# A change to a kernel

A Trainium2 kernel in raw Bass. Each change is traced through the code before it is run; then its result is given, and at the end why.

## The inputs

From the reference program:

~~~python
D_MODEL = 2048
BATCH = 1
SEQ = 256
DEPTH = 1
D_MIX = D_MODEL
D_CONF = D_MIX // 2
D_SC = D_MIX - D_CONF
CONF_KERNEL = 31
SC_KERNEL = 3
D_IN_PROJ = 2 * D_CONF + 3 * D_SC
PEER_HEADS = 8
N_KEYS = 128
N_EXPERTS = N_KEYS * N_KEYS
D_KEY = 256
D_HALF = D_KEY // 2
TOPK_HALF = 16
TOPK = 16
TOKEN_BLOCK = 128
LN_EPS = 1e-5
DEEPNORM_ALPHA = (2.0 * DEPTH) ** 0.25
DEEPNORM_BETA = (8.0 * DEPTH) ** -0.25
kernel_name = 'hybrid_conformer_shortconv_peer_layer'
_drawn_inputs = setup_inputs
def setup_inputs(seed: int = 0) -> dict:
    key = jax.random.key(seed)
    ks = jax.random.split(key, 20)
    f32 = jnp.float32
    L = DEPTH
    def nrm(k, shape, scale):
        return jax.random.normal(k, shape, f32) * scale
    return {
        'x': jax.random.normal(ks[0], (BATCH, SEQ, D_MODEL), f32),
        'w_in': nrm(ks[1], (L, D_MODEL, D_IN_PROJ), D_MODEL ** -0.5),
        'b_in': nrm(ks[2], (L, D_IN_PROJ), 0.02),
        'conf_conv_w': nrm(ks[3], (L, CONF_KERNEL, D_CONF), CONF_KERNEL ** -0.5),
        'conf_conv_b': nrm(ks[4], (L, D_CONF), 0.02),
        'conf_ln_g': 1.0 + nrm(ks[5], (L, D_CONF), 0.02),
        'conf_ln_b': nrm(ks[6], (L, D_CONF), 0.02),
        'sc_conv_w': nrm(ks[7], (L, SC_KERNEL, D_SC), SC_KERNEL ** -0.5),
        'sc_conv_b': nrm(ks[8], (L, D_SC), 0.02),
        'w_out': nrm(ks[9], (L, D_MIX, D_MODEL), D_MIX ** -0.5 * DEEPNORM_BETA),
        'b_out': nrm(ks[10], (L, D_MODEL), 0.02),
        'ln1_g': 1.0 + nrm(ks[11], (L, D_MODEL), 0.02),
        'ln1_b': nrm(ks[12], (L, D_MODEL), 0.02),
        'w_q': nrm(ks[13], (L, D_MODEL, PEER_HEADS * D_KEY), D_MODEL ** -0.5),
        'sub_keys': nrm(ks[14], (L, PEER_HEADS, 2, N_KEYS, D_HALF), D_HALF ** -0.5),
        'peer_u': nrm(ks[15], (L, N_EXPERTS, D_MODEL), D_MODEL ** -0.5),
        'peer_v': nrm(ks[16], (L, N_EXPERTS, D_MODEL), DEEPNORM_BETA),
        'ln2_g': 1.0 + nrm(ks[17], (L, D_MODEL), 0.02),
        'ln2_b': nrm(ks[18], (L, D_MODEL), 0.02),
    }
def setup_inputs(seed=0):
    import zlib
    import numpy as np
    out = dict(_drawn_inputs(seed))
    spreads = {}
    factors = {'conf_ln_g': 2.901, 'conf_ln_b': 3.508, 'sc_conv_b': 2.734, 'ln2_g': 2.826, 'ln2_b': 2.842}
    for name, (base, spread) in spreads.items():
        noise = np.random.default_rng([zlib.crc32(name.encode()), seed]).standard_normal(out[name].shape)
        drawn = base * np.exp(spread * noise) if base else spread * noise
        out[name] = __import__('jax').numpy.asarray(drawn.astype(out[name].dtype))
    for name, factor in factors.items():
        out[name] = (out[name] * factor).astype(out[name].dtype)
    return out
~~~

## The kernel

This version passes the check below. Parts that the changes do not touch are left out, as marked.

~~~python
import concourse.bass as bass
from concourse import mybir
from contextlib import ExitStack
P = 128
T = 256
TB = T // P
D = 2048
KT = D // P
HALF = KT // 2
CONF_TILES = 8
SC_TILES = 8
TAPS = 31
SC_TAPS = 3
HEADS = 8
TOPK = 16
N_KEYS = 128
DCH = 512
# ... lines 18 to 41 stand in the diff
SPLIT = 4
LEAD = 3
# ... lines 44 to 47 left out
U_Q = U_OUT + NCH * HALF
U_UP = U_Q + 2 * 2 * HEADS
# ... lines 50 to 67 stand in the diff
    if g < G_LAST:
        return U_DOWN + 2 * NCH * g + 2 * j
# ... lines 70 to 80 left out
    before = U_DEEP // RAW if raw_slot(u) < RAW else 0
# ... lines 82 to 103 left out
def build(nc, x_t, x_nat, w_in, w_out, w_q, u_w, v_w, params, sub_keys, b_out, ln1_g, ln1_b, ln2_g, ln2_b, out):
# ... lines 105 to 107 left out
    f16 = mybir.dt.float16
    u32 = mybir.dt.uint32
    ALU = mybir.AluOpType
    ACT = mybir.ActivationFunctionType
    AX = mybir.AxisListType
    ds = bass.ds
    ctx = ExitStack()
    with ctx:
        def sb(name, shape, dt, where=ctx):
            return where.enter_context(nc.sbuf_tensor(name, shape, dt))
        def sem(name):
            return ctx.enter_context(nc.semaphore(name))
        raw = sb("raw", [P, RAW, HALF * P], f32)
        w_hi = [sb(f"w_hi{i}", [P, HALF * P], f32r) for i in range(SPLIT)]
        w_lo = [sb(f"w_lo{i}", [P, HALF * P], f32r) for i in range(SPLIT)]
        stats = sb("stats", [P, TB, NCH, 6], f32)
# ... lines 124 to 142 stand in the diff
        raw_late = sb("raw_late", [P, RAW_LATE, HALF * P], f32, down1)
        down1.close()
        xt_hi = sb("xt_hi", [P, KT, T], f32r)
        xt_lo = sb("xt_lo", [P, KT, T], f32r)
        early = ExitStack()
# ... lines 148 to 164 left out
        iota = sb("iota", [P, P], f32, early)
        ident = sb("ident", [P, P], f32, early)
        early.close()
        route = ExitStack()
# ... lines 169 to 174 left out
        hv = [sb(f"hv{i}", [P, TB, TOPK], f32, route) for i in range(2)]
        hidx = sb("hidx", [P, TB, 2 * HEADS, TOPK], u32, route)
        hidx_f = sb("hidx_f", [P, TB, 2 * HEADS, TOPK], f32, route)
        tv = sb("tv", [P, TB, HEADS, TOPK], f32, route)
        tci = sb("tci", [P, TB, HEADS, TOPK], u32, route)
# ... lines 180 to 189 stand in the diff
        acc = sb("acc", [P, TB, D], f32, x1_place)
        x1_place.close()
        down2 = ExitStack()
        res = sb("res", [P, TB, D], f32, down2)
# ... lines 194 to 206 left out
        hid = sb("hid", [P, N_KEYS, TD], f32)
# ... lines 208 to 211 left out
        stage = sb("stage", [P, STAGE, SPARSE], f32)
# ... lines 213 to 218 left out
        sp_act = sb("sp_act", [P, PICKS], f32)
        sp_coef = sb("sp_coef", [P, PICKS], f32)
        sp_tok = sb("sp_tok", [P, 2], f32)
        fold_f = sp_row[:, 0:2, :].rearrange("p a k -> p (a k)")
        fold = sb("fold", [P, P], f32r)
# ... lines 224 to 244 stand in the diff
        def v_bank(j, b):
            return bank[(2 + 2 * j + b) % 8]
# ... lines 247 to 258 left out
        iota_done = sem("iota_done")
# ... lines 260 to 293 left out
        s_copied = sem("s_copied")
        rt = sem("rt")
# ... lines 296 to 314 stand in the diff
        ln2_rstd = sem("ln2_rstd")
        neg_done = sem("neg_done")
# ... lines 317 to 322 left out
        sp_in = sem("sp_in")
        tok_done = sem("tok_done")
        sp_chain = sem("sp_chain")
        idx_done = sem("idx_done")
        stage_out = sem("stage_out")
        act_in = [sem(f"act_in{i}") for i in range(PICKS // PICKS_IN)]
# ... lines 329 to 344 left out
        PER_HEAD = 2 * 10 + 2 + 10
# ... lines 346 to 351 left out
        def _(sp):
            def load(u, src):
                if u >= RAW:
                    before = raw_before(u)
                    if before is None:
                        sp.wait_ge(used, USED0 + U_DOWN)
                    else:
                        wait_lo(sp, before, before)
                sp.dma_start(raw_of(u), src).then_inc(raw_in[raw_slot(u)], 16)
            def load_x(c):
                sp.dma_start(xt_raw[:, 4 * c:4 * c + 4, :], x_t[:, 4 * c:4 * c + 4, :]).then_inc(xt_in[c], 16)
# ... lines 363 to 370 left out
            def copy_unit(n):
                g, j, h = n // (2 * JOINED), n // 2 % JOINED, n % 2
                sp.dma_start(v_rows_of[:, 2 * g + h, :, j, :],
                             v_w[2 * NCH * g + 2 * j + h].rearrange("p (e c) -> p e c", c=DCH))\
# ... lines 375 to 383 stand in the diff
            stream(w_in, 0, RAW, 4 * RAW)
            sp.dma_start(acc[:, :, :], x_nat.rearrange("(b p) d -> p b d", p=P)).then_inc(xn_in, 16)
            stream(w_in, 0, 4 * RAW, 7 * RAW)
            sp.dma_start(bo[:, :], b_out.to_broadcast([P, D])).then_inc(bo_in, 16)
            stream(w_in, 0, 7 * RAW, 10 * RAW)
            sp.dma_start(keys[:, :], sub_keys).then_inc(keys_in, 16)
            stream(w_in, 0, 10 * RAW, U_OUT)
            stream(w_out, U_OUT, 0, U_Q - U_OUT)
            for dst, src in ((ln_g, ln1_g), (ln_b, ln1_b)):
                sp.dma_start(dst, src.to_broadcast([P, D])).then_inc(ln1_in, 16)
# ... lines 394 to 398 left out
            sp.wait_ge(x1_done, TB * NCH)
            sp.dma_start(x1_dram.rearrange("b p d -> p b d"), acc[:, :, :]).then_inc(x1_out, 16)
# ... lines 401 to 404 left out
            sp.wait_ge(x1_out, 16)
            sp.wait_ge(clo_done, 2 * 6)
            sp.dma_start(res[:, :, :], x1_dram.rearrange("b p d -> p b d")).then_inc(res_in, 16)
            stream(v_w, U_DOWN, 16 * RAW, 24 * RAW)
            sp.wait_ge(clo_done, 2 * 11)
            for dst, src in ((ln2g, ln2_g), (ln2b, ln2_b)):
                sp.dma_start(dst[:, :], src.to_broadcast([P, D])).then_inc(ln2_in, 16)
# ... lines 412 to 417 left out
            for n, (b, d) in enumerate(LN2_VECTOR):
                sp.wait_ge(fin, n + 1)
                sp.dma_start(out[b * P:(b + 1) * P, d * DCH:(d + 1) * DCH],
                             res[:, b, d * DCH:(d + 1) * DCH]).then_inc(out_done, 16)
            sp.wait_ge(out_done, 16 * NCH * TB)
        @block.gpsimd
        def _(pool):
# ... lines 425 to 432 stand in the diff
            nc.gpsimd.memset(scpad[:, 0:SC_TAPS - 1], 0.0).then_inc(pool_done, 1)
            pool.wait_ge(pool_done, 4)
            nc.gpsimd.affine_select(out=ident[:, :], in_=ident[:, :], compare_op=ALU.not_equal, fill=1.0,
                                    base=0, pattern=[[-1, P]], channel_multiplier=1).then_inc(pool_done, 1)
            def stream_rest(first, end):
                assert first % RAW == 0 and end % RAW == 0
                with pool.Fori(first // RAW, end // RAW) as i:
                    for s in range(RAW):
                        if not vector_takes(end - RAW + s):
                            pool.wait_ge(hi_done, RAW * i + s + 1)
                            nc.gpsimd.tensor_tensor(w_lo[s][:, :], raw[:, s, :], w_hi[s][:, :].bitcast(f32),
                                                    ALU.subtract).then_inc(lo_done[s], SPLIT)
            stream_rest(U_Q, U_UP)
            pool.wait_ge(x1_out, 16)
            nc.gpsimd.iota(sp_tok[:, 0:1], [[1, 1]], base=0, channel_multiplier=1,
                           allow_small_or_imprecise_dtypes=True).then_inc(tok_done, 1)
            nc.gpsimd.memset(fold_f, 0.0).then_inc(fold_made, 1)
            pool.wait_ge(fold_made, 1)
            nc.gpsimd.tensor_tensor(fold_f[:, 0:SPARSE], ident[:, 0:SPARSE], ident[:, SPARSE:P],
                                    ALU.add).then_inc(fold_made, 1)
# ... lines 453 to 455 left out
            def gather_rows(k):
# ... lines 457 to 460 left out
                nc.gpsimd.indirect_dma_start(
                    rows[k % ROWS][:, 0:JOINED * DCH], None, v_rows,
                    bass.IndirectOffsetOnAxis(sp_idx[:, 1, k:k + 1], 0)).then_inc(rows_in[k % ROWS], 16)
                nc.gpsimd.indirect_dma_start(
                    rows[k % ROWS][:, JOINED * DCH:D], None, v_ends,
                    bass.IndirectOffsetOnAxis(sp_idx[:, 2, k:k + 1], 0)).then_inc(rows_in[k % ROWS], 16)
            def gather_acts(first, end):
                for k in range(first, end):
# ... lines 469 to 476 stand in the diff
                gather_rows(k)
            pool.wait_ge(stage_out, 16 * (N_KEYS // STORED))
# ... lines 479 to 484 left out
            pool.wait_ge(picked_done, PICKS)
            nc.gpsimd.dma_start(rows[2][P - SPARSE:P, :], picked[0:SPARSE, :]).then_inc(half_in, 16)
            pool.wait_ge(ln2_in, 32)
            for n, (b, d) in enumerate(LN2_POOL):
                sl = slice(d * DCH, (d + 1) * DCH)
                pool.wait_ge(normed, 2 * n + 2)
                nc.gpsimd.tensor_tensor(res[:, b, sl], res[:, b, sl], ln2g[:, sl], ALU.mult).then_inc(pool_ln, 1)
                pool.wait_ge(pool_ln, n + 1)
                nc.gpsimd.tensor_tensor(res[:, b, sl], res[:, b, sl], ln2b[:, sl], ALU.add).then_inc(fin_pool, 1)
        @block.scalar
        def _(act):
# ... lines 496 to 559 left out
            for h in range(2):
# ... lines 561 to 565 left out
                nc.scalar.activation(mix_hi[:, 4 * h:4 * h + 4, :], cacc[:, 1, 4 * h:4 * h + 4, :],
                                     ACT.Copy).then_inc(a_hi_done, 1)
# ... lines 568 to 579 left out
            def scores_out(t):
                act.wait_ge(s_ready, t + 1)
                nc.scalar.activation(s_all[:, t, :], bank[6 + t % 2][:, 0:T], ACT.Copy).then_inc(s_copied, 1)
            for t in range(2 * HEADS):
# ... lines 584 to 588 left out
                if t >= 2:
                    act.wait_ge(s_ready, t - 1)
# ... lines 591 to 612 stand in the diff
                if c0:
# ... lines 614 to 633 stand in the diff
                    act.wait_ge(used, USED0 + down_unit(g - 2, NCH - 1) + 2)
                elif g > G_LAST:
# ... lines 636 to 643 stand in the diff
                u = U_UP + 2 * c
                hi(u + HLEAD, u + HLEAD)
                if c == 0:
                    scores_out(2 * HEADS - 1)
                if c == EXP_AT:
# ... lines 649 to 665 stand in the diff
                    acts_out(c)
                if c == COEF0_AT:
                    coef_hi(0)
            def split_high(j):
                if j == 0:
                    act.wait_ge(picked_done, PICKS)
# ... lines 672 to 677 left out
                nc.scalar.activation(y_part[j % 2][0][:, :], v_bank(j, 1), ACT.Copy).then_inc(split_hi, 1)
# ... lines 679 to 687 left out
            for turn, b in enumerate((1, 0)):
# ... lines 689 to 692 left out
                mine = [d for block, d in LN2_POOL if block == b]
# ... lines 694 to 707 left out
        def _(dve):
            tt = nc.vector.tensor_tensor
            ts = nc.vector.tensor_scalar
            stt = nc.vector.scalar_tensor_tensor
            def lo(u, slot_u):
                if vector_takes(slot_u):
                    dve.wait_ge(hi_done, u + 1)
                    hi_w, lo_w = parts_of(slot_u)
                    tt(lo_w[:, :], raw_of(slot_u), hi_w[:, :].bitcast(f32),
                       ALU.subtract).then_inc(lo_done[slot_u % SPLIT], SPLIT)
# ... lines 718 to 865 left out
            for h in range(2):
                sl = slice(4 * h, 4 * h + 4)
# ... lines 868 to 957 left out
            R = [PER_HEAD * HEADS]
# ... lines 959 to 971 left out
            dve.wait_ge(rt, R[0])
            H4 = HEADS // 2
            decodes = [(half, b, h) for half in range(2) for b in range(TB) for h in (0, H4)]
            def matches(n):
                half, b, h = decodes[n]
                link_rt(tt(eq[n % 2], tab_f[:, half, b, h:h + H4].unsqueeze(2).to_broadcast([P, H4, TOPK, TOPK]),
                        iota16.unsqueeze(1).to_broadcast([P, H4, TOPK, TOPK]), ALU.is_equal))
            matches(0)
            for n, (half, b, h) in enumerate(decodes):
                e = eq[n % 2]
                mine = hidx_f[:, b, :, :].rearrange("p (h two) k -> p h two k", two=2)[:, h:h + H4, half, :]
                dve.wait_ge(rt, R[0])
                link_rt(tt(e, e, mine.unsqueeze(3).to_broadcast([P, H4, TOPK, TOPK]), ALU.mult))
                product = R[0]
                if n + 1 < len(decodes):
                    matches(n + 1)
                dve.wait_ge(rt, product)
                link_rt(nc.vector.tensor_reduce(sel[:, half, b, h:h + H4], e.rearrange("p h j k -> p h k j"),
                                                AX.X, ALU.add))
            dve.wait_ge(rt_exp, 1)
            link_rt(nc.vector.tensor_reduce(ssum[:, :, :], sel[:, 2], AX.X, ALU.add))
            dve.wait_ge(rt, R[0])
            link_rt(nc.vector.reciprocal(ssum[:, :, :], ssum[:, :, :]))
# ... lines 995 to 1055 stand in the diff
                dve.wait_ge(chi_done, 2 * g + 2)
                tt(lo_c[:, :, :], hid[:, mine, 0:P], hi_c[:, :, :].bitcast(f32), ALU.subtract).then_inc(clo_done, 1)
                tt(both_c[:, :, TD - P:P], hid[:, mine, P:TD], both_c[:, :, 0:TD - P].bitcast(f32),
                   ALU.subtract).then_inc(clo_done, 1)
            def selections():
# ... lines 1061 to 1064 left out
                dve.wait_ge(sp_in, 32)
# ... lines 1066 to 1084 left out
                then(stt(sp_row[:, 2, :], sp_f[:, 2, :], float(P), sp_row[:, 2, :], ALU.mult, ALU.add))
                then(stt(sp_row[:, 0, :], sp_sel[:, 0, :], float(SPARSE), sp_row[:, 0, :], ALU.mult, ALU.add))
                dve.wait_ge(sp_chain, n[0])
                then(stt(sp_row[:, 2, :], sp_sel[:, 0, :], 2.0, sp_row[:, 2, :], ALU.mult, ALU.add))
                dve.wait_ge(sp_chain, n[0])
# ... lines 1090 to 1095 stand in the diff
                tt(sp_coef[:, sl], sp_act[:, sl], sp_sel[:, 2, sl], ALU.mult).then_inc(coef_done, 1)
            def pick(k):
# ... lines 1098 to 1107 left out
            def split_low(j):
                dve.wait_ge(split_hi, j + 1)
                tt(y_part[j % 2][1][:, :], v_bank(j, 1), y_part[j % 2][0][:, :].bitcast(f32),
                   ALU.subtract).then_inc(split_lo, 1)
            def add_picked(n):
                mine = slice(P - SPARSE, P)
                if n == 0:
                    dve.wait_ge(picked_done, PICKS)
                    dve.wait_ge(res_in, 16)
                    part = picked
                else:
                    dve.wait_ge(half_in, 16)
                    dve.wait_ge(res_added, 1)
# ... lines 1121 to 1148 stand in the diff
            def add_down(b, d):
                return link(stt(x2_in(b, d), columns(res, b, d), ALPHA, x2_in(b, d), ALU.mult, ALU.add))
            def add_folded(d):
                dve.wait_ge(folded, d + 1)
                dve.wait_ge(res_added, 2)
                chunk_stats(1, d, add_down(1, d), x2_in)
            for u in range(U_DOWN, U_END):
# ... lines 1156 to 1162 stand in the diff
                    if pick_unit(k) == u:
                        pick(k)
# ... lines 1165 to 1180 left out
            def rstd_out():
                dve.wait_ge(ln_chain, chain[0])
                nc.vector.memset(stats[:, 1, 0, 0:1], 0.0).then_inc(ln2_rstd, 1)
# ... lines 1184 to 1207 left out
        def _(pe):
            mm = nc.tensor.matmul
            def stationary_unit(u, slot_u, half, dst, x_ready=None):
                wait_lo(pe, u, slot_u)
                hi_w, lo_w = w_hi[slot_u % SPLIT], w_lo[slot_u % SPLIT]
                for k in range(HALF):
# ... lines 1214 to 1216 left out
                    sl = slice(k * P, (k + 1) * P)
# ... lines 1218 to 1240 left out
            def out_units(u0, k0, d, first, last):
                whole = not (last and d == NCH - 1)
                for n, blocks in [(n, [0, 1]) for n in range(4)] if whole else [(n, [b]) for b in (0, 1) for n in range(4)]:
                    wait_lo(pe, u0 + n, u0 + n)
                    hi_w, lo_w = w_hi[(u0 + n) % SPLIT], w_lo[(u0 + n) % SPLIT]
                    for k in range(2):
# ... lines 1247 to 1253 left out
                        for b in blocks:
                            a1, a2 = mix_hi[:, kk, b * P:(b + 1) * P], mix_lo[:, kk, b * P:(b + 1) * P]
                            dst = y_banks[d][b][:, :]
# ... lines 1257 to 1293 left out
            def up_half(c, h, c_ring):
                u = U_UP + 2 * c + h
                if h == 0 and not (isinstance(c, int) and c < 2):
                    pe.wait_ge(gelu_done, PART_OF_TILE * (c - 1))
# ... lines 1298 to 1307 left out
            for t in range(2, 2 * HEADS):
                u = U_Q + 2 * t
                pe.wait_ge(qt_done, t - 1)
                stationary_unit(u, u, 0, bank[4 + t % 2][:, 0:T])
                scores(t - 1)
                stationary_unit(u + 1, u + 1, 1, bank[4 + t % 2][:, 0:T])
            pe.wait_ge(qt_done, 2 * HEADS - 1)
            up_half(0, 0, 0)
# ... lines 1316 to 1356 stand in the diff
                wait_lo(pe, u, ur)
                hi_w, lo_w = parts_of(ur)
                hi_c, lo_c, both_c = pair
                for e in range(2):
# ... lines 1361 to 1367 left out
                    if 1 in blocks:
                        mm(v_bank(j, 1), both_c[:, n, :], w1, start=st, stop=False)
                        i = mm(v_bank(j, 1), both_c[:, n, :], w2, start=False, stop=en)
                return i
# ... lines 1372 to 1381 stand in the diff
                        n = 2 * j + h
                        down(U_DOWN + 2 * NCH * g + n, U_DOWN + n, j, h, c_sets[slot], [0, 1], first)\
# ... lines 1384 to 1389 left out
            def fold_chunk(j):
                pe.wait_ge(split_lo, j + 1)
                mm(v_bank(j, 1), fold[:, :], y_part[j % 2][0][:, :], start=True, stop=False)
                mm(v_bank(j, 1), fold[:, :], y_part[j % 2][1][:, :], start=False, stop=True).then_inc(folded, 1)
            pe.wait_ge(fold_made, 3)
            for j in range(NCH - 1):
                for g in range(G_LAST, GROUPS):
                    if j == 0:
                        pe.wait_ge(clo_done, 2 * g + 2)
                    for h in range(2):
                        u = down_unit(g, j) + h
                        down(u, u, j, h, c_sets[coef_slot(g)], [0, 1], False, g == GROUPS - 1).then_inc(used, 1)
# ... lines 1402 to 1414 left out
_OUT_SHAPE = (1, T, D)
def kernel(**inputs):
# ... lines 1417 to 1422 left out
    order = [t for i in range(c) for t in (i, c + i)] + [2 * c + t for i in range(s) for t in (s + i, 2 * s + i, i)]
# ... lines 1424 to 1452 left out
    for name, value in laid.items():
        value = _np.ascontiguousarray(value)
        arrays[f"in_{name}_dram"] = value
        args.append(nc.dram_tensor(f"in_{name}_dram", value.shape, _mybir.dt.from_np(value.dtype),
                                   kind="ExternalInput").ap())
    args.append(nc.dram_tensor("out_dram", _OUT_SHAPE[1:], _mybir.dt.float32, kind="ExternalOutput").ap())
# ... lines 1459 to 1461 left out
~~~

## The check

Each version is built for the chip and then run in the instruction-level simulator with its race detector on. The run must end, and the outputs must be finite and agree with the reference within bounds. A version can fail by a data race, a semaphore race, a deadlock, NaN or inf, wrong values, a read of memory that it has not written, or a refusal by the build. The simulator fills memory that was never written with NaN and refuses most reads of bytes that still belong to an earlier tile.

## Change 1, to the kernel above

~~~diff
--- before.py
+++ after.py
@@ -18,24 +18,16 @@
 NCH = D // DCH
 GROUP = 4
 GROUPS = N_KEYS // GROUP
-BATCH = 8
-INNER = 2
-OUTER = BATCH // INNER
 SPARSE = 64
 TD = T - SPARSE
-NB = TD // BATCH
+SELECTED = HEADS * TOPK
 HALVES = P // SPARSE
 PICKS = HEADS * TOPK // HALVES
 ROWS = 3
 PICKS_IN = 16
-PART_OF_TILE = 6
+PART_OF_TILE = 2
 STAGE = 12
 STORED = 4
-PARTS = 2
-LOWER = 2.0 ** 11
-EXPONENT = 0x7F800000
-FRACTION = 0x007FFFFF
-ONE = 0x3F800000
 ALPHA = 2.0 ** 0.25
 EPS = 1e-5
 RAW = 4
@@ -50,18 +42,23 @@
 U_DOWN = U_UP + 2 * N_KEYS
 U_END = U_DOWN + 2 * NCH * GROUPS
 EXP_AT = 5
-SEL_AT = 13
-U_ROUTED = U_UP + 32
-GATE0 = 16
-GATE_STEP = 3
+SEL_AT = 10
+ROUTED_AT = 30
+U_ROUTED = U_UP + 48
+GATED_AT = 95
+RELAY0_AT, RELAY1_AT = 20, 25
+SAME = 8
+TOKENS = 32
+ZEROED = 4
+ARRAYS = TD // TOKENS
+QUARTERS = P // TOKENS
+EACH = SELECTED // QUARTERS
 COEF0_AT = 122
 LAST = 4
 G_LAST = GROUPS - LAST
 U_LAST = U_DOWN + 2 * NCH * G_LAST
-def gate_tile(m):
-    return GATE0 + GATE_STEP * m
-def gated_tokens(c):
-    return BATCH * len([m for m in range(NB) if gate_tile(m) <= c])
+def gates_unit(g):
+    return U_UP + 2 * (GATED_AT + g - 2) + 9
 def coef_slot(g):
     return g % 2 if g <= G_LAST else 2 + g - G_LAST - 1
 def down_unit(g, j):
@@ -124,19 +121,14 @@
         mv = sb("mv", [P, TB, 2], f32)
         rstd = sb("rstd", [P, TB, 1], f32)
         neg_mean = sb("neg_mean", [P, TB, 1], f32)
-        iota_t = sb("iota_t", [P, N_KEYS, INNER], f16)
-        tab1 = sb("tab1", [P, T], f16)
-        tab2 = sb("tab2", [P, T], f16)
-        gate_p = sb("gate_p", [P, T], bf16)
-        gate_t = sb("gate_t", [P, PARTS, T], f16)
-        oh1 = sb("oh1", [P, OUTER, N_KEYS, INNER], bf16)
+        g_buf = sb("g_buf", [P, 2, ARRAYS, GROUP, TOKENS], f32)
         def coefs(name, where):
             return [sb(f"{name}_{part}", [P, GROUP, P], f32r, where) for part in ("hi", "lo", "both")]
-        down0 = ExitStack()
-        c_sets = [coefs("c0", down0)]
-        down0.close()
-        gtmp = sb("gtmp", [P, N_KEYS, BATCH], f32)
-        oh2g = sb("oh2g", [P, OUTER, PARTS, N_KEYS, INNER], f16)
+        scat = ExitStack()
+        tok = sb("tok", [P, 3], f32, scat)
+        sc = sb("sc", [P, ARRAYS, 2, EACH], f32, scat)
+        scat.close()
+        c_sets = [coefs("c0", ctx)]
         down1 = ExitStack()
         c_sets += [coefs(f"c{i}", down1) for i in (1, 2)]
         rows_late = [sb("rows2", [P, D], f32, down1)]
@@ -180,10 +172,13 @@
         tab_f = sb("tab_f", [P, 2, TB, HEADS, TOPK], f32, route)
         sel = sb("sel", [P, 3, TB, HEADS, TOPK], f32, route)
         ssum = sb("ssum", [P, TB, HEADS], f32, route)
-        gate = sb("gate", [P, T], f32, route)
-        gate_e = sb("gate_e", [P, T], u32, route)
-        gate_m = sb("gate_m", [P, T], u32, route)
-        gate_r = sb("gate_r", [P, T], f32, route)
+        ids = sb("ids", [P, TB, SELECTED], f32, route)
+        d_ids = sb("d_ids", [P, SELECTED], f32, route)
+        d_gates = sb("d_gates", [P, SELECTED], f32, route)
+        d_own = sb("d_own", [P, PICKS], f32, route)
+        place_f = [sb(f"place_f{i}", [P, n], f32, route) for i, n in enumerate((SELECTED, PICKS))]
+        sums = [sb(f"sums{i}", [P, 2, n], f32, route) for i, n in enumerate((SELECTED, PICKS))]
+        tok_u = sb("tok_u", [P, 1], u32, route)
         route.close()
         x1_place = ExitStack()
         sb("x1_pad", [P, 112, T], f32, x1_place)
@@ -224,21 +219,21 @@
         x1_dram = nc.dram_tensor("x1_spill", [TB, P, D], f32, kind="Internal").ap()
         act_dram = nc.dram_tensor("act_spill", [N_KEYS * N_KEYS * SPARSE, 1], f32, kind="Internal").ap()
         act_tiles = act_dram.rearrange("(c p t) o -> p c (t o)", c=N_KEYS, p=P, t=SPARSE)
+        gate_array = [nc.dram_tensor(f"gate_spill{a}", [P * N_KEYS * TOKENS, 1], f32, kind="Internal").ap()
+                      for a in range(ARRAYS)]
+        gate_tiles = [x.rearrange("(p g c) o -> p g (c o)", p=P, g=GROUPS, c=GROUP * TOKENS) for x in gate_array]
         v_rows = nc.dram_tensor("v_rows", [N_KEYS * N_KEYS, JOINED * DCH], f32, kind="Internal").ap()
         v_rows_of = v_rows.rearrange("(p g e) (j c) -> p g e j c", p=P, e=2, c=DCH)
         v_ends = v_w.rearrange("u p (e c) -> (u p e) c", c=DCH)
         psum = ctx.enter_context(nc.psum_tensor("psum", [P, 8, DCH], f32))
         bank = [psum[:, i, :] for i in range(8)]
-        gate_psum = psum[:, 2:6, :].rearrange("p k c -> p (k c)")\
-            .rearrange("p (t w e) -> p w e t", t=BATCH, w=PARTS, e=N_KEYS)
         eq = [psum[:, 2 + 2 * i:4 + 2 * i, :].rearrange("p k c -> p (k c)")
               .rearrange("p (h j k) -> p h j k", j=TOPK, k=TOPK) for i in range(2)]
         iota16 = bank[6][:, 0:TOPK * TOPK].rearrange("p (j k) -> p j k", j=TOPK)
         tab_u = bank[7].bitcast(u32).rearrange("p (w b h k) -> p w b h k", w=2, b=TB, h=HEADS)
-        def gate_part(w, e0, e1):
-            return gate_psum[:, w, e0:e1, :]
-        def tile_pair(c):
-            return hid[:, c, :]
+        same = [psum[:, 2 + 2 * i:4 + 2 * i, :].rearrange("p k c -> p (k c)").rearrange("p (a s) -> p a s", a=SAME)
+                for i in range(2)]
+        all_ids = [bank[6][:, TOPK * TOPK:TOPK * TOPK + SELECTED], bank[6][:, DCH - SELECTED:DCH]]
         y_banks = [[bank[6], bank[7]], [bank[4], bank[5]], [bank[1], bank[3]], [bank[0], bank[2]]]
         def x1_bank(b, d):
             return y_banks[d][b]
@@ -296,19 +291,19 @@
         rt_exp_in = sem("rt_exp_in")
         rt_exp = sem("rt_exp")
         sel_done = sem("sel_done")
-        sel_tr = sem("sel_tr")
-        tabs_copied = sem("tabs_copied")
-        tabs_done = sem("tabs_done")
+        id_done = sem("id_done")
+        d_in = sem("d_in")
+        dup = sem("dup")
+        tok2_done = sem("tok2_done")
+        scat_ready = sem("scat_ready")
+        routed = sem("routed")
+        zero_made = sem("zero_made")
+        zero_out = sem("zero_out")
+        relaid = sem("relaid")
+        scattered = [sem(f"scattered{i}") for i in range(ARRAYS)]
+        g_in = [sem(f"g_in{i}") for i in range(2)]
+        gated_done = sem("gated_done")
         gelu_done = sem("gelu_done")
-        hid_done = sem("hid_done")
-        oh1_eq = sem("oh1_eq")
-        oh1_done = sem("oh1_done")
-        oh2_eq = sem("oh2_eq")
-        oh2_done = sem("oh2_done")
-        g_done = sem("g_done")
-        g_copied = sem("g_copied")
-        g_added = sem("g_added")
-        g_folded = sem("g_folded")
         chi_done = sem("chi_done")
         clo_done = sem("clo_done")
         ln2_in = sem("ln2_in")
@@ -375,9 +370,29 @@
                     .then_inc(v_copied[n % 2], 16)
             def copies_by(u):
                 return V_UNITS * min(max(u - COPY0, 0), COPY1 - COPY0) // (COPY1 - COPY0)
+            def zeros(n):
+                if n == 0:
+                    sp.wait_ge(zero_made, 1)
+                for a in range(ARRAYS):
+                    sp.dma_start(gate_tiles[a][:, ZEROED * n:ZEROED * (n + 1), :],
+                                 g_buf[:, 0, 0:ZEROED].rearrange("p g k t -> p g (k t)")).then_inc(zero_out, 16)
+            def gates(g):
+                if g == 0:
+                    for done in scattered:
+                        sp.wait_ge(done, 16 * EACH)
+                if g >= 2:
+                    sp.wait_ge(gated_done, g - 1)
+                for a in range(ARRAYS):
+                    sp.dma_start(g_buf[:, g % 2, a].rearrange("p k t -> p (k t)"), gate_tiles[a][:, g, :])\
+                        .then_inc(g_in[g % 2], 16)
             def stream(src, base, first, end):
                 for n in range(first, end):
                     u = base + n
+                    if 16 <= u < 16 + 8 * GROUPS // ZEROED and u % 8 == 0:
+                        zeros((u - 16) // 8)
+                    for g in range(GROUPS):
+                        if u == gates_unit(g):
+                            gates(g)
                     load(u, src[n])
                     for m in range(copies_by(u), copies_by(u + 1)):
                         copy_unit(m)
@@ -425,8 +440,9 @@
             nc.gpsimd.iota(iota[:, :], [[1, P]], base=0, channel_multiplier=0,
                            allow_small_or_imprecise_dtypes=True).then_inc(iota_done, 1)
             pool.wait_ge(iota_done, 1)
-            nc.gpsimd.tensor_copy(iota_t[:, :, :], iota[:, :].unsqueeze(2).to_broadcast([P, P, INNER]))\
-                .then_inc(iota_done, 1)
+            nc.gpsimd.iota(tok[:, 0:1], [[1, 1]], base=0, channel_multiplier=1,
+                           allow_small_or_imprecise_dtypes=True).then_inc(iota_done, 1)
+            nc.gpsimd.memset(g_buf[:, :, :, :], 0.0).then_inc(zero_made, 1)
             nc.gpsimd.memset(ident[:, :], 0.0).then_inc(pool_done, 1)
             nc.gpsimd.memset(ones[:, :], 1.0 / (CONF_TILES * P)).then_inc(pool_done, 1)
             nc.gpsimd.memset(apad[:, :, 0:TAPS - 1], 0.0).then_inc(pool_done, 1)
@@ -469,8 +485,16 @@
                     nc.gpsimd.indirect_dma_start(
                         sp_act[:, k:k + 1], None, act_dram,
                         bass.IndirectOffsetOnAxis(sp_idx[:, 0, k:k + 1], 0)).then_inc(act_in[k // PICKS_IN], 16)
+            pool.wait_ge(zero_out, 16 * ARRAYS * GROUPS // ZEROED)
+            pool.wait_ge(relaid, 16 * ARRAYS * QUARTERS)
+            for k in range(EACH):
+                for a in range(ARRAYS):
+                    if k:
+                        pool.wait_ge(scattered[a], 16 * k)
+                    nc.gpsimd.indirect_dma_start(
+                        gate_array[a], bass.IndirectOffsetOnAxis(sc[:, a, 1, k:k + 1].bitcast(u32), 0),
+                        sc[:, a, 0, k:k + 1], None).then_inc(scattered[a], 16)
             pool.wait_ge(idx_done, 1)
-            pool.wait_ge(sel_tr, 1)
             for done in v_copied:
                 pool.wait_ge(done, 16 * V_UNITS // 2)
             for k in range(2):
@@ -591,22 +615,17 @@
                 nc.scalar.activation(q_t[t % 2][:, :], bank[4 + t % 2][:, 0:T], ACT.Copy).then_inc(qt_done, 1)
                 hi(u + HLEAD + 1, u + HLEAD + 1)
             def gelu(c):
-                n = gated_tokens(c)
                 act.wait_ge(used, USED0 + U_UP + 2 * c + 2)
                 if c == 0:
                     act.wait_ge(x1_out, 16)
+                if c == ROUTED_AT:
+                    act.wait_ge(routed, 1)
+                    act.wait_ge(sp_in, 32)
+                    act.wait_ge(relaid, 16 * ARRAYS * QUARTERS)
                 if c >= STAGE and c % STORED == 0:
                     act.wait_ge(stage_out, 16 * ((c - STAGE) // STORED + 1))
-                parts = [(stage[:, c % STAGE, :], TD, T)]
-                if n < TD:
-                    parts.append((hid[:, c, n:TD], n, TD))
-                if n:
-                    if c - 2 >= GATE0:
-                        act.wait_ge(hid_done, c - 1 - GATE0)
-                    parts.append((bank[6 + c % 2][:, 0:n], 0, n))
-                for dst, t0, t1 in parts:
-                    i = nc.scalar.activation(dst, bank[c % 2][:, t0:t1], ACT.Gelu)
-                    i.then_inc(gelu_done, PART_OF_TILE // len(parts))
+                for dst, t0, t1 in ((stage[:, c % STAGE, :], TD, T), (hid[:, c, :], 0, TD)):
+                    nc.scalar.activation(dst, bank[c % 2][:, t0:t1], ACT.Gelu).then_inc(gelu_done, 1)
             def acts_out(c):
                 c0 = c - STORED + 1
                 act.wait_ge(gelu_done, PART_OF_TILE * (c + 1))
@@ -614,20 +633,8 @@
                     act.wait_ge(stage_out, 16 * (c0 // STORED))
                 act.dma_start(act_tiles[:, c0:c0 + STORED, :], stage[:, c0 % STAGE:c0 % STAGE + STORED, :])\
                     .then_inc(stage_out, 16)
-            def gates_out(m):
-                e = gate_tile(m)
-                act.wait_ge(g_done, m + 1)
-                if m == 0:
-                    act.wait_ge(sp_in, 32)
-                nc.scalar.activation(hid[:, e:N_KEYS, BATCH * m:BATCH * (m + 1)], gate_part(0, e, N_KEYS), ACT.Copy)\
-                    .then_inc(g_copied, 1)
-                if m:
-                    act.wait_ge(g_folded, m)
-                nc.scalar.activation(gtmp[:, 0:e, :], gate_part(0, 0, e), ACT.Copy).then_inc(g_copied, 1)
             def coef_hi(g):
-                act.wait_ge(g_folded, NB)
-                if GROUP * (g + 1) > GATE0:
-                    act.wait_ge(hid_done, GROUP * (g + 1) - GATE0)
+                act.wait_ge(gated_done, g + 1)
                 if g == 1:
                     act.wait_ge(used, USED0 + U_DOWN)
                 elif 2 <= g <= G_LAST:
@@ -636,8 +643,6 @@
                     act.wait_ge(clo_done, 2 * 15)
                 hi_c, _, both_c = c_sets[coef_slot(g)]
                 mine = slice(GROUP * g, GROUP * (g + 1))
-                if g == 0:
-                    act.wait_ge(g_done, NB)
                 nc.scalar.activation(hi_c[:, :, :], hid[:, mine, 0:P], ACT.Copy).then_inc(chi_done, 1)
                 nc.scalar.activation(both_c[:, :, 0:TD - P], hid[:, mine, P:TD], ACT.Copy).then_inc(chi_done, 1)
             for c in range(N_KEYS):
@@ -649,17 +654,34 @@
                     act.wait_ge(rt_exp_in, 1)
                     nc.scalar.activation(sel[:, 2], sel[:, 2], ACT.Exp).then_inc(rt_exp, 1)
                 if c == SEL_AT:
-                    act.wait_ge(sel_tr, 1)
-                    nc.scalar.activation(gate[:, :], bank[6][:, 0:T], ACT.Copy).then_inc(tabs_copied, 1)
-                    nc.scalar.activation(tab2[:, :], bank[5][:, 0:T], ACT.Copy).then_inc(tabs_copied, 1)
                     act.wait_ge(sel_done, 1)
+                    act.wait_ge(id_done, 1)
+                    mine = slice(0, SPARSE)
+                    for half in range(HALVES):
+                        to = slice(half * SPARSE, (half + 1) * SPARSE)
+                        act.dma_start(d_ids[to, :], ids[mine, TB - 1, :]).then_inc(d_in, 16)
+                        act.dma_start(d_own[to, :], ids[mine, TB - 1, half * PICKS:(half + 1) * PICKS]).then_inc(d_in, 16)
+                        act.dma_start(d_gates[to, :], sel[mine, 2, TB - 1, :, :].rearrange("p h k -> p (h k)"))\
+                            .then_inc(d_in, 16)
                     for half in range(HALVES):
                         act.dma_start(sp_sel[half * SPARSE:(half + 1) * SPARSE, :, :],
                                       sel[P - SPARSE:P, :, TB - 1, half * HEADS // HALVES:(half + 1) * HEADS // HALVES, :]
                                       .rearrange("p w h k -> p w (h k)")).then_inc(sp_in, 16)
-                for m in range(NB):
-                    if gate_tile(m) == c:
-                        gates_out(m)
+                if c == RELAY0_AT:
+                    act.wait_ge(scat_ready, 1)
+                    for a in range(P // TOKENS):
+                        for q in range(QUARTERS):
+                            act.dma_start(sc[TOKENS * q:TOKENS * (q + 1), a, :, :],
+                                          sums[0][TOKENS * a:TOKENS * (a + 1), :, EACH * q:EACH * (q + 1)])\
+                                .then_inc(relaid, 16)
+                if c == RELAY1_AT:
+                    act.wait_ge(scat_ready, 2)
+                    for a in range(P // TOKENS, ARRAYS):
+                        for q in range(QUARTERS):
+                            half, part = q // HALVES, q % HALVES
+                            p0 = SPARSE * half + TOKENS * (a - P // TOKENS)
+                            act.dma_start(sc[TOKENS * q:TOKENS * (q + 1), a, :, :],
+                                          sums[1][p0:p0 + TOKENS, :, EACH * part:EACH * (part + 1)]).then_inc(relaid, 16)
                 hi(u + HLEAD + 1, u + HLEAD + 1)
                 gelu(c)
                 if c % STORED == STORED - 1:
@@ -995,61 +1017,58 @@
             dve.wait_ge(rt, R[0])
             tt(sel[:, 2], sel[:, 2], ssum[:, :, :].unsqueeze(3).to_broadcast([P, TB, HEADS, TOPK]),
                ALU.mult).then_inc(sel_done, 1)
-            dve.wait_ge(sel_tr, 1)
-            nc.vector.tensor_copy(tab1[:, :], bank[4][:, 0:T]).then_inc(tabs_done, 1)
-            dve.wait_ge(tabs_copied, 1)
-            nc.vector.tensor_single_scalar(gate_e[:, :], gate[:, :].bitcast(u32), EXPONENT,
-                                           ALU.bitwise_and).then_inc(tabs_done, 1)
-            ts(gate_m[:, :], gate[:, :].bitcast(u32), FRACTION, ONE, ALU.bitwise_and,
-               ALU.bitwise_or).then_inc(tabs_done, 1)
-            dve.wait_ge(tabs_done, 3)
-            nc.vector.tensor_copy(gate_p[:, :], gate_e[:, :].bitcast(f32)).then_inc(tabs_done, 1)
-            nc.vector.tensor_copy(gate_t[:, 0, :], gate_m[:, :].bitcast(f32)).then_inc(tabs_done, 1)
-            dve.wait_ge(tabs_done, 5)
-            tt(gate_r[:, :], gate_m[:, :].bitcast(f32), gate_t[:, 0, :], ALU.subtract).then_inc(tabs_done, 1)
-            dve.wait_ge(tabs_done, 6)
-            nc.vector.tensor_scalar_mul(gate_t[:, 1, :], gate_r[:, :], LOWER).then_inc(tabs_done, 1)
-            dve.wait_ge(tabs_done, 7)
-            dve.wait_ge(tabs_copied, 2)
-            def keys_of(tab, t0):
-                return tab[:, t0:t0 + BATCH].rearrange("p (o i) -> p o i", i=INNER).unsqueeze(2)\
-                    .to_broadcast([P, OUTER, N_KEYS, INNER])
-            all_keys = iota_t[:, :, :].unsqueeze(1).to_broadcast([P, OUTER, N_KEYS, INNER])
-            def onehot1(m):
-                t0 = BATCH * m
-                if m:
-                    dve.wait_ge(g_done, m)
-                tt(oh1[:, :, :, :], all_keys, keys_of(tab1, t0), ALU.is_equal).then_inc(oh1_eq, 1)
-                dve.wait_ge(oh1_eq, m + 1)
-                tt(oh1[:, :, :, :], oh1[:, :, :, :], keys_of(gate_p, t0), ALU.mult).then_inc(oh1_done, 1)
-            def onehot2(m):
-                t0 = BATCH * m
-                if m:
-                    dve.wait_ge(g_done, m)
-                tt(oh2g[:, :, 0, :, :], all_keys, keys_of(tab2, t0), ALU.is_equal).then_inc(oh2_eq, 1)
-            def gated(m):
-                t0 = BATCH * m
-                dve.wait_ge(oh2_eq, m + 1)
-                for w in (1, 0):
-                    if w == 0:
-                        dve.wait_ge(oh2_done, PARTS * m + 1)
-                    tt(oh2g[:, :, w, :, :], oh2g[:, :, 0, :, :], keys_of(gate_t[:, w], t0),
-                       ALU.mult).then_inc(oh2_done, 1)
-            def gates_in(m):
-                e = gate_tile(m)
-                sl = slice(BATCH * m, BATCH * (m + 1))
-                dve.wait_ge(g_copied, 2 * m + 2)
-                stt(hid[:, e:N_KEYS, sl], gate_part(1, e, N_KEYS), 1.0 / LOWER, hid[:, e:N_KEYS, sl],
-                    ALU.mult, ALU.add).then_inc(g_added, 1)
-                stt(gtmp[:, 0:e, :], gate_part(1, 0, e), 1.0 / LOWER, gtmp[:, 0:e, :],
-                    ALU.mult, ALU.add).then_inc(g_added, 1)
-                dve.wait_ge(g_added, 2 * m + 2)
-                dve.wait_ge(gelu_done, PART_OF_TILE * e)
-                tt(hid[:, 0:e, sl], hid[:, 0:e, sl], gtmp[:, 0:e, :], ALU.mult).then_inc(g_folded, 1)
-            def gate_tile_of(c):
-                n = gated_tokens(c)
-                dve.wait_ge(gelu_done, PART_OF_TILE * (c + 1))
-                tt(hid[:, c, 0:n], bank[6 + c % 2][:, 0:n], hid[:, c, 0:n], ALU.mult).then_inc(hid_done, 1)
+            n_dup = [0]
+            def link_dup(ins):
+                n_dup[0] += 1
+                ins.then_inc(dup, 1)
+            def flat(x):
+                return x.rearrange("p h k -> p (h k)")
+            dve.wait_ge(rt, R[0])
+            for b in range(TB):
+                i = stt(ids[:, b], flat(sel[:, 0, b]), float(N_KEYS), flat(sel[:, 1, b]), ALU.mult, ALU.add)
+                if b == TB - 1:
+                    i.then_inc(id_done, 1)
+                else:
+                    link_dup(i)
+            dve.wait_ge(iota_done, 2)
+            link_dup(nc.vector.tensor_copy(tok_u[:, :], tok[:, 0:1]))
+            dve.wait_ge(dup, n_dup[0])
+            link_dup(nc.vector.tensor_single_scalar(tok_u[:, :], tok_u[:, :], TOKENS - 1, ALU.bitwise_and))
+            dve.wait_ge(dup, n_dup[0])
+            link_dup(nc.vector.tensor_copy(tok[:, 1:2], tok_u[:, :]))
+            dve.wait_ge(dup, n_dup[0])
+            dve.wait_ge(sel_done, 1)
+            def merge(part, own, everyone, gates, n):
+                link_dup(nc.vector.tensor_copy(all_ids[part], everyone))
+                dve.wait_ge(dup, n_dup[0])
+                link_dup(ts(place_f[part][:, :], own, float(TOKENS), tok[:, 1:2], ALU.mult, ALU.add))
+                dve.wait_ge(dup, n_dup[0])
+                link_dup(nc.vector.tensor_copy(sums[part][:, 1, :].bitcast(u32), place_f[part][:, :]))
+                def matches(m):
+                    link_dup(tt(same[m % 2], own[:, SAME * m:SAME * (m + 1)].unsqueeze(2).to_broadcast([P, SAME, SELECTED]),
+                                all_ids[part].unsqueeze(1).to_broadcast([P, SAME, SELECTED]), ALU.is_equal))
+                matches(0)
+                for m in range(n // SAME):
+                    dve.wait_ge(dup, n_dup[0])
+                    link_dup(tt(same[m % 2], same[m % 2], gates.unsqueeze(1).to_broadcast([P, SAME, SELECTED]), ALU.mult))
+                    product = n_dup[0]
+                    if m + 1 < n // SAME:
+                        matches(m + 1)
+                    dve.wait_ge(dup, product)
+                    i = nc.vector.tensor_reduce(sums[part][:, 0, SAME * m:SAME * (m + 1)], same[m % 2], AX.X, ALU.add)
+                    if m + 1 < n // SAME:
+                        link_dup(i)
+                    else:
+                        dve.wait_ge(dup, n_dup[0])
+                        i.then_inc(scat_ready, 1)
+            merge(0, ids[:, 0], ids[:, 0], flat(sel[:, 2, 0]), SELECTED)
+            dve.wait_ge(d_in, 16 * 3 * HALVES)
+            merge(1, d_own[:, :], d_ids[:, :], d_gates[:, :], PICKS)
+            def gate_group(g):
+                dve.wait_ge(gelu_done, PART_OF_TILE * GROUP * (g + 1))
+                dve.wait_ge(g_in[g % 2], 16 * ARRAYS * (g // 2 + 1))
+                mine = hid[:, GROUP * g:GROUP * (g + 1), :].rearrange("p k (a t) -> p a k t", a=ARRAYS)
+                tt(mine, mine, g_buf[:, g % 2], ALU.mult).then_inc(gated_done, 1)
             def coef_lo(g):
                 hi_c, lo_c, both_c = c_sets[coef_slot(g)]
                 mine = slice(GROUP * g, GROUP * (g + 1))
@@ -1090,6 +1109,9 @@
                 then(nc.vector.tensor_scalar_add(sp_row[:, 2, :], sp_row[:, 2, :], float(2 * JOINED * 2 * P)))
                 dve.wait_ge(sp_chain, n[0])
                 nc.vector.tensor_copy(sp_idx[:, :, :], sp_row[:, 0:3, :]).then_inc(idx_done, 1)
+                dve.wait_ge(scat_ready, 2)
+                dve.wait_ge(idx_done, 1)
+                nc.vector.memset(stats[:, 0, 0, 0:1], 0.0).then_inc(routed, 1)
             def pick_coefs(n):
                 sl = slice(PICKS_IN * n, PICKS_IN * (n + 1))
                 dve.wait_ge(act_in[n], 16 * PICKS_IN)
@@ -1121,28 +1143,14 @@
                     part = rows[2]
                 stt(res[mine, TB - 1, :], part[mine, :], 1.0 / ALPHA, res[mine, TB - 1, :],
                     ALU.mult, ALU.add).then_inc(res_added, 1)
-            onehot1(0)
-            onehot2(0)
-            gated(0)
             for c in range((U_ROUTED - LEAD - U_UP) // 2, N_KEYS):
                 u = U_UP + 2 * c + LEAD
-                at = (c - GATE0) % GATE_STEP
-                m = (c - GATE0) // GATE_STEP + 1
-                if u >= U_ROUTED:
-                    lo(u, u)
-                if c > GATE0:
-                    gate_tile_of(c - 1)
-                if c > GATE0 and m < NB and at == 1:
-                    onehot1(m)
-                if c > GATE0 and m < NB and at == 2:
-                    onehot2(m)
-                if u + 1 >= U_ROUTED:
-                    lo(u + 1, u + 1)
-                if c > GATE0 and m < NB and at == 2:
-                    gated(m)
-                if c >= GATE0 and at == 0 and m - 1 < NB:
-                    gates_in(m - 1)
-                if c == GATE0 + 4:
+                if c >= GATED_AT and c - GATED_AT < GROUPS - 1:
+                    gate_group(c - GATED_AT)
+                for v in (u, u + 1):
+                    if v >= U_ROUTED:
+                        lo(v, v)
+                if c == ROUTED_AT - 5:
                     selections()
                 if c == COEF0_AT:
                     coef_lo(0)
@@ -1156,7 +1164,7 @@
                 if u + LEAD < U_END:
                     lo(u + LEAD, u + LEAD)
                 if u == U_DOWN:
-                    gate_tile_of(N_KEYS - 1)
+                    gate_group(GROUPS - 1)
                 if u in coef_at:
                     coef_lo(coef_at[u])
                 for k in range(PICKS):
@@ -1316,41 +1324,11 @@
             scores(2 * HEADS - 1)
             up_half(0, 1, 0)
             pe.wait_ge(qt_done, 2 * HEADS)
-            def up(c, c_ring, between=None):
+            def up(c, c_ring):
                 up_half(c, 0, c_ring)
-                if between:
-                    between()
                 up_half(c, 1, c_ring)
-            def transpose_selections():
-                pe.wait_ge(sel_done, 1)
-                for w in range(3):
-                    for b in range(TB):
-                        i = nc.tensor.transpose(bank[4 + w][:, b * P:(b + 1) * P],
-                                                sel[:, w, b].rearrange("p h k -> p (h k)"), ident[:, :])
-                i.then_inc(sel_tr, 1)
-            def gate_batch(m):
-                pe.wait_ge(oh1_done, m + 1)
-                pe.wait_ge(oh2_done, PARTS * m + PARTS)
-                if not (isinstance(m, int) and m == 0):
-                    pe.wait_ge(g_added, 2 * m)
-                for t in range(BATCH):
-                    i = mm(bank[2 + t // 2][:, (t % 2) * PARTS * N_KEYS:(t % 2 + 1) * PARTS * N_KEYS], oh1[:, t // INNER, :, t % INNER],
-                           oh2g[:, t // INNER, :, :, t % INNER].rearrange("p w e -> p (w e)"), start=True, stop=True)
-                i.then_inc(g_done, 1)
             up(1, 1)
-            with pe.Fori(1, SEL_AT // 2) as i:
-                for r in range(2):
-                    up(2 * i + r, r)
-            for c in range(SEL_AT // 2 * 2, GATE0):
-                up(c, c, transpose_selections if c == SEL_AT else None)
-            def gate_round(i, first):
-                for r in range(2 * GATE_STEP):
-                    m = 2 * i + r // GATE_STEP
-                    up(GATE0 + 2 * GATE_STEP * i + r, r, (lambda: gate_batch(m)) if r % GATE_STEP == 0 else None)
-            gate_round(0, True)
-            with pe.Fori(1, NB // 2) as i:
-                gate_round(i, False)
-            with pe.Fori((GATE0 + GATE_STEP * NB) // 2, N_KEYS // 2) as i:
+            with pe.Fori(1, N_KEYS // 2) as i:
                 for r in range(2):
                     up(2 * i + r, r)
             def down(u, ur, j, h, pair, blocks, first=False, last=False):
@@ -1372,10 +1350,6 @@
             def group(g, slot, first=False):
                 pe.wait_ge(clo_done, 2 * g + 2)
                 for j in range(NCH):
-                    if first and j == 0:
-                        pe.wait_ge(g_added, 2 * NB)
-                    if first and j == 2:
-                        pe.wait_ge(hid_done, N_KEYS - GATE0)
                     if first and j == 3:
                         pe.wait_ge(gelu_done, PART_OF_TILE * N_KEYS)
                     for h in range(2):
~~~

### Trace

1. Hunks in order.
- Constants: the batch/one-hot set goes; `PART_OF_TILE` 6→2, `SELECTED`=128, `SEL_AT` 13→10, `U_ROUTED`=`U_UP`+48, `TOKENS`=32, `ARRAYS`=6, `QUARTERS`=4, `EACH`=32.
- SBUF: `iota_t`, `tab*`, `gate_*`, `oh1`, `oh2g`, `gtmp` go; `g_buf`, `tok`, `sc` come; `c0` moves to `ctx` over the closed `scat`. `route` loses four gate tiles and gains `ids`, `d_*`, `place_f`, `sums`, `tok_u`.
- DRAM: six `gate_spill`. PSUM: `same` in banks 2-5, `all_ids` in bank 6.
- Semaphores: twelve go, eighteen come.
- SP: `zeros`, `gates`. Pool: `tok`, the `g_buf` memset, scatters. ACT: `gelu` simplified, `gates_out` gone, relays added. DVE: `merge`, `gate_group`, `routed`. PE: transposes and gate matmuls gone, one up loop.

2. Space. Removed low tiles: 512·4 + 1024 + 2048 + 4096 + 4096 = 13312 bytes. Added: `g_buf` 2·6·4·32·4 = 6144 and `c0` 3·4·128·4 = 6144, so 12288; `tok` and `sc` (1548) lie inside `c0`. `route`: 4096 out, about 4612 in. It shares space with the larger `x1_place`, whose pad alone is 114688. The total does not grow. The first lines of `route` are left out, so its start address is not on the page.

3. Does the DRAM index name the right gate? `ids` = sel0·128 + sel1, then `place_f` = id·32 + (p & 31). `gate_tiles` reads "(p g c)", so p = sel0, tile = sel1, token = low five bits. The removed one-hot product put table 0 on partitions and table 1 on the tile axis, the same placement. The largest index, below 2^19, is exact in fp32.

4. Tokens. TD = 192: arrays 0-3 are block 0, arrays 4-5 are partitions 0-63 of block 1. Relay 0, a=3, q=3: `sc[96:128,3]` from `sums[0][96:128,:,96:128]`. Relay 1, a=5, q=3: half 1, part 1, p0 = 64+32 = 96, columns 32:64. `d_own` on partitions 64-127 holds picks 64-127 of tokens 0-63, so this is token 32+t with picks 96-127. Every `sc` element is written: 16 + 8 = 24 transfers, and `relaid` waits 16·24. The uint32 bits travel in fp32 transfers of equal dtype, uncast.

5. Duplicate experts in one token: can a gate be lost? The Trainium skill's DMA page says a destination index repeated in one scatter leaves one writer's data. `merge` compares each id with all 128 and sums the matching gates, so every duplicate carries the identical sum; which one lands makes no difference. Across k, `pool.wait_ge(scattered[a], 16 * k)` orders successive scatters into one array.

6. `merge` operands. `matches` takes `own` in SBUF and `all_ids` in PSUM; the product takes `same` in PSUM and `gates` in SBUF. The PSUM page allows VectorE at most one PSUM tensor input, and `matches` and the product each keep to one. `same[i]` is 8·128 = 1024 floats, two banks. Part 0 runs m=0..15, part 1 runs 0..7. For m=7, the product follows a wait on `n_dup[0]`, which counts reduce 6; `matches(8)` then rewrites the buffer that reduce 6 read, in order. The last reduce increments `scat_ready` rather than `dup`; its buffer `same[1]` is next written in part 1 after `d_in` and several later `dup` waits on the same strict-FIFO engine. The index half of `sums` was complete before the wait on `product`.

7. PSUM neighbours. `iota16` ends at column 256 of bank 6; `all_ids` uses 256:384 and 384:512. With transposes and gate matmuls gone, PE's up tiles use banks 0 and 1. PE's first down work waits `clo_done`, which follows `gated_done`, `g_in` and `scattered`, hence the merges. Dropping `g_added` and `hid_done` waits there leaves no reader; j==3 still waits `gelu_done` for banks 0 and 1.

8. Zeroing. Units 16, 24, ..., 72 give n=0..7, six transfers each: 48, and Pool waits 16·6·32//4 = 768. SP waits `zero_made` first. Source `g_buf[:,0,0:4]` is [P,4,128], destination the same. `gates(0)` rewrites `g_buf` only after all `scattered`, themselves behind `zero_out`.

9. `gates` semaphore. g=0: U_UP+195, waits 6×512. g=2 waits `gated_done`≥1, so parity 0 has already been consumed before it is incremented again. Group 30 waits 16·6·16 = 1536 on parity 0. Neither a mixed increment nor a buffer overwrite is open.

10. Could SP and DVE block each other? `gates(31)` stands before load U_UP+257 and needs group 29, done at DVE c=124, where lows through unit 250 suffice. `gate_group(29)` needs tile 119's gelu. Group 30 at c=125 needs tile 123, whose low parts were made by c=122. Group 31 comes at `U_DOWN`. Early: DVE starts at c=22, u=U_UP+47, and skips 47 as below `U_ROUTED`. ACT at c=20 and 25 needs `scat_ready`, produced before that loop; at 30 it needs `routed`, produced at DVE c=25 after lows to unit 54. No cycle appears. The call that streams units below `U_ROUTED` on Pool is left out.

11. Aliases. `c0` covers `sc` and `tok`; `coef_hi(0)` waits `gated_done`, behind every scatter. `hid` seems to share bytes with `route`: `gelu(30)` waits `routed`, `sp_in` and `relaid`, which cover merges, `d_in`, and relay reads. Tiles 0-29 cover 23040 bytes; whether `route` starts above that rests on the left-out pad, so no clash is shown.

12. Counts. `gelu` increments twice, `PART_OF_TILE`=2. `d_in`: six transfers, 96. `iota_done` still reaches 2 and `pool_done` 5. The `stats` memset for `routed` precedes the LN2 statistics through `gelu_done`. `gate_group` uses three free dims [6,4,32] on each operand, in place.

13. Weighing: no fault follows from the printed lines. The riskiest new access is the repeated-index scatter, closed by the merged sums, the per-array wait and SP's wait on all `scattered`. The residual risk is the early `hid` tiles against the unseen `route` offset. The forecast is a pass.

Verdict before the run: it passes the check (chance of passing: 71 in 100).

### Result

The version passed the check.

## Why change 1 passed

A near version failed with a data race:

~~~text
RaceCondition: Single-core race (core 0)
WRITE(gate_spill) without proper synchronization with prior op WRITE(gate_spill) that updates scattered1 to 256, but this WRITE only waited on scattered1 >= 224. Both are SDMA packets (numbered per (queue, engine) ring, over the whole run, in the order their producers registered them): prior is packet #47 on SWDGE queue 0 (qPoolDynamic) engine 0; current is packet #49 on SWDGE queue 0 (qPoolDynamic) engine 0: same ring (engine 0), but no packet from #47 up to (not including) #49 carries DMB or WB, and a bit on the later packet itself orders nothing before it. Remedy: DMB or WB on the earlier p [cut]
[cut]
~~~

From that version to this one (the hunks that bear on the fault; 9 others are left out):

~~~diff
--- before.py
+++ after.py
@@ -212,6 +220,7 @@
         act_dram = nc.dram_tensor("act_spill", [N_KEYS * N_KEYS * SPARSE, 1], f32, kind="Internal").ap()
         act_tiles = act_dram.rearrange("(c p t) o -> p c (t o)", c=N_KEYS, p=P, t=SPARSE)
-        gate_dram = nc.dram_tensor("gate_spill", [P * N_KEYS * TD, 1], f32, kind="Internal").ap()
-        gate_tiles = gate_dram.rearrange("(p c t) o -> p c (t o)", p=P, c=N_KEYS, t=TD)
+        gate_array = [nc.dram_tensor(f"gate_spill{a}", [P * N_KEYS * TOKENS, 1], f32, kind="Internal").ap()
+                      for a in range(ARRAYS)]
+        gate_tiles = [x.rearrange("(p g c) o -> p g (c o)", p=P, g=GROUPS, c=GROUP * TOKENS) for x in gate_array]
         v_rows = nc.dram_tensor("v_rows", [N_KEYS * N_KEYS, JOINED * DCH], f32, kind="Internal").ap()
         v_rows_of = v_rows.rearrange("(p g e) (j c) -> p g e j c", p=P, e=2, c=DCH)
@@ -291,5 +300,6 @@
         zero_made = sem("zero_made")
         zero_out = sem("zero_out")
-        scattered = [sem(f"scattered{i}") for i in range((SELECTED + PICKS) // SCATTERS_IN)]
+        relaid = sem("relaid")
+        scattered = [sem(f"scattered{i}") for i in range(ARRAYS)]
         g_in = [sem(f"g_in{i}") for i in range(2)]
         gated_done = sem("gated_done")
@@ -364,11 +374,24 @@
                 if n == 0:
                     sp.wait_ge(zero_made, 1)
-                sp.dma_start(gate_tiles[:, 2 * GROUP * n:2 * GROUP * (n + 1), :],
-                             g_buf.rearrange("p s k t -> p (s k) t")).then_inc(zero_out, 16)
+                for a in range(ARRAYS):
+                    sp.dma_start(gate_tiles[a][:, ZEROED * n:ZEROED * (n + 1), :],
+                                 g_buf[:, 0, 0:ZEROED].rearrange("p g k t -> p g (k t)")).then_inc(zero_out, 16)
+            def gates(g):
+                if g == 0:
+                    for done in scattered:
+                        sp.wait_ge(done, 16 * EACH)
+                if g >= 2:
+                    sp.wait_ge(gated_done, g - 1)
+                for a in range(ARRAYS):
+                    sp.dma_start(g_buf[:, g % 2, a].rearrange("p k t -> p (k t)"), gate_tiles[a][:, g, :])\
+                        .then_inc(g_in[g % 2], 16)
             def stream(src, base, first, end):
                 for n in range(first, end):
                     u = base + n
-                    if u >= 16 and u % 4 == 0 and u < 16 + 4 * N_KEYS // (2 * GROUP):
-                        zeros((u - 16) // 4)
+                    if 16 <= u < 16 + 8 * GROUPS // ZEROED and u % 8 == 0:
+                        zeros((u - 16) // 8)
+                    for g in range(GROUPS):
+                        if u == gates_unit(g):
+                            gates(g)
                     load(u, src[n])
                     for m in range(copies_by(u), copies_by(u + 1)):
@@ -463,19 +486,13 @@
                         sp_act[:, k:k + 1], None, act_dram,
                         bass.IndirectOffsetOnAxis(sp_idx[:, 0, k:k + 1], 0)).then_inc(act_in[k // PICKS_IN], 16)
-            pool.wait_ge(zero_out, 16 * N_KEYS // (2 * GROUP))
-            n_scat = 0
-            for part, n in enumerate((SELECTED, PICKS)):
-                pool.wait_ge(scat_ready, part + 1)
-                for k in range(n):
+            pool.wait_ge(zero_out, 16 * ARRAYS * GROUPS // ZEROED)
+            pool.wait_ge(relaid, 16 * ARRAYS * QUARTERS)
+            for k in range(EACH):
+                for a in range(ARRAYS):
+                    if k:
+                        pool.wait_ge(scattered[a], 16 * k)
                     nc.gpsimd.indirect_dma_start(
-                        gate_dram, bass.IndirectOffsetOnAxis(sc_idx[part][:, k:k + 1], 0),
-                        sc_gate[part][:, k:k + 1], None).then_inc(scattered[n_scat // SCATTERS_IN], 16)
-                    n_scat += 1
-            for done in scattered:
-                pool.wait_ge(done, 16 * SCATTERS_IN)
-            for g in range(GROUPS):
-                if g >= 2:
-                    pool.wait_ge(gated_done, g - 1)
-                nc.gpsimd.dma_start(g_buf[:, g % 2], gate_tiles[:, GROUP * g:GROUP * (g + 1), :]).then_inc(g_in[g % 2], 16)
+                        gate_array[a], bass.IndirectOffsetOnAxis(sc[:, a, 1, k:k + 1].bitcast(u32), 0),
+                        sc[:, a, 0, k:k + 1], None).then_inc(scattered[a], 16)
             pool.wait_ge(idx_done, 1)
             for done in v_copied:
@@ -650,4 +668,19 @@
                                       sel[P - SPARSE:P, :, TB - 1, half * HEADS // HALVES:(half + 1) * HEADS // HALVES, :]
                                       .rearrange("p w h k -> p w (h k)")).then_inc(sp_in, 16)
+                if c == RELAY0_AT:
+                    act.wait_ge(scat_ready, 1)
+                    for a in range(P // TOKENS):
+                        for q in range(QUARTERS):
+                            act.dma_start(sc[TOKENS * q:TOKENS * (q + 1), a, :, :],
+                                          sums[0][TOKENS * a:TOKENS * (a + 1), :, EACH * q:EACH * (q + 1)])\
+                                .then_inc(relaid, 16)
+                if c == RELAY1_AT:
+                    act.wait_ge(scat_ready, 2)
+                    for a in range(P // TOKENS, ARRAYS):
+                        for q in range(QUARTERS):
+                            half, part = q // HALVES, q % HALVES
+                            p0 = SPARSE * half + TOKENS * (a - P // TOKENS)
+                            act.dma_start(sc[TOKENS * q:TOKENS * (q + 1), a, :, :],
+                                          sums[1][p0:p0 + TOKENS, :, EACH * part:EACH * (part + 1)]).then_inc(relaid, 16)
                 hi(u + HLEAD + 1, u + HLEAD + 1)
                 gelu(c)
~~~

The easiest place to break is the stream of scatters into the gate spill. Two heads of one token may pick the same expert, so two scatters can write the same element.

The near version put all of them in one `gate_dram`, with only `pool.wait_ge(scat_ready, part + 1)` before each part; the waits on `scattered` came after the last. Its message names two writes of `gate_spill`. The earlier raises `scattered1` to 256, the sixteenth increment there, and is packet 47 of its ring. The later had only 224 behind it. No printed line waits for 224. That the pair shares an element through one expert is likely; the message does not say. It does state the rule: sharing a ring does not order two writes when no packet from the earlier up to the later carries DMB or WB. The Trainium skill's DMA page agrees: the ordering that a kernel author has between two DMAs is the completion semaphore.

Here `pool.wait_ge(scattered[a], 16 * k)` lets scatter k into array a start only after all k earlier ones landed. The arrays are separate tensors, and the relay sends every pick of a token to one array, so six scatters may overlap safely. Repeats inside one scatter stay possible, but `merge` gives each the same sum. SP reads back only after `sp.wait_ge(done, 16 * EACH)` on all six.

The trace in hindsight. The forecast was right. Step 5 decided it: the per-array wait is the line that the near version's failure isolates. The merged sums, which step 5 also needs for repeats inside one scatter, are not among the printed differences. Step 9 closed the read-back with 6 waits at 512.



The recounts hold: 13312 bytes removed against 12288 added, 4612 in `route`, 24 relay transfers, 768 for `zero_out`, 1536 for group 30.

Steps 2 and 11 rested on left-out lines for where `route` starts against the 23040 bytes of tiles 0 to 29, and step 10 on an unprinted Pool call. The pass settles those doubts for the simulator only; a chip was not run.

To carry over. When gates are scattered by indirect DMA with indices that can repeat, check that every later scatter into the same DRAM tensor waits on the full count of the earlier ones, and that repeats inside one scatter carry equal values; one queue or ring does not order them.
